# A change to a kernel

A Trainium2 kernel in raw Bass. Each change is traced through the code before it is run; then its result is given, and at the end why.

## The inputs

From the reference program:

~~~python
D_MODEL = 1024
BATCH = 1
SEQ = 512
DEPTH = 1
GRID_W = 64
CTX_LEN = 256
D_HYENA = 512
HYENA_ORDER = 2
FILTER_EMB = 33
FILTER_WIDTH = 64
FILTER_TARGET = 1e-2
FAST_DECAY_PCT = 0.3
SLOW_DECAY_PCT = 1.5
N_HEADS = 4
HEAD_DIM = 64
D_ATTN = N_HEADS * 2 * HEAD_DIM
ROPE_BASE = 10000.0
Q_BLOCK = 128
D_FF = ((8 * D_MODEL + 3 * 256 - 1) // (3 * 256)) * 256
EPS = 1e-6
OFF_Q = (HYENA_ORDER + 1) * D_HYENA
OFF_K = OFF_Q + D_ATTN
OFF_V = OFF_K + D_ATTN
OFF_G = OFF_V + D_ATTN
N_COLS = OFF_G + 2 * D_MODEL
DEPTH_2 = 2
N_MIXERS = 2
CHUNK = 128
GMLP_WIDTH = 2 * D_MODEL
GMLP_GROUPS = 8
GMLP_GROUP_DIM = GMLP_WIDTH // GMLP_GROUPS
FOX_HEAD_DIM = 64
FOX_HEADS = D_MODEL // FOX_HEAD_DIM
FOX_WIDTH = FOX_HEADS * FOX_HEAD_DIM
D_FF_2 = 4 * D_MODEL
N_GMLP = (DEPTH_2 + 1) // 2
N_FOX = DEPTH_2 // 2
RMS_EPS = 1e-6
LN_EPS = 1e-5
_drawn_inputs = setup_inputs
def setup_inputs(seed=0):
    out = dict(first_inputs(seed))
    for name, value in second_inputs(seed + 1).items():
        if name != "x":
            out[name + "_2"] = value
    return out
def setup_inputs(seed=0):
    import zlib
    import numpy as np
    out = dict(_drawn_inputs(seed))
    spreads = {}
    factors = {'g_mix_post': 2.955,
     'g_ffn_post': 3.081,
     'hy_conv_b': 8.0,
     'hy_f_b1': 3.416,
     'hy_f_b2': 2.826,
     'hy_f_freq': 8.0,
     'lambda_q1': 8.0,
     'lambda_k1': 8.0,
     'lambda_q2': 3.493,
     'att_subln_g': 4.174,
     'gmlp_ln_g_2': 7.426,
     'gmlp_ln_b_2': 7.322,
     'fox_q_g_2': 8.0,
     'fox_k_g_2': 8.0,
     'mix_norm_g_2': 3.221}
    for name, (base, spread) in spreads.items():
        noise = np.random.default_rng([zlib.crc32(name.encode()), seed]).standard_normal(out[name].shape)
        drawn = base * np.exp(spread * noise) if base else spread * noise
        out[name] = __import__('jax').numpy.asarray(drawn.astype(out[name].dtype))
    for name, factor in factors.items():
        out[name] = (out[name] * factor).astype(out[name].dtype)
    return out
~~~

## The kernel

This version passes the check below. Parts that the changes do not touch are left out, as marked.

~~~python
import math
from contextlib import ExitStack
import concourse.bass as bass
from concourse import mybir
F32 = mybir.dt.float32
F32R = mybir.dt.float32r
ALU = mybir.AluOpType
ACT = mybir.ActivationFunctionType
AX = mybir.AxisListType
P = 128
D = 1024
KD = D // P
L = 512
NT = L // P
CTX = 256
NKEY = L + CTX
KT = NKEY // P
HEADS = 4
HY = 512
HC = HY // P
FF = 2816
FC = FF // P
EPS = 1e-6
LN_EPS = 1e-5
LAM_INIT = 0.2
MAGIC = 12582912.0
RING = 4
ADA_T = 48
PHASES = [("hyena", 12, 12), ("qkv", 12, 12), ("mix", 24, 32), ("wout", 8, 8), ("gateup", 44, 44),
          ("down", 24, 8), ("g_in", 32, 32), ("g_out", 16, 8),
          ("up0a", 16, 16), ("dn0a", 16, 8), ("up0b", 16, 16), ("dn0b", 16, 8),
          ("fox", 32, 32), ("fox_out", 8, 8),
          ("up1a", 16, 16), ("dn1a", 16, 8), ("up1b", 16, 16), ("dn1b", 16, 8)]
TB, CB = {}, {}
_t, _c = 0, RING
for _n, _nt, _nc in PHASES:
    TB[_n], CB[_n] = _t, _c
    _t += _nt
    _c += _nc
TILES = _t
COLS, NCOLS = {}, 0
for _n, _w in [("g_mix_pre", 8), ("g_mix_post", 8), ("g_ffn_pre", 8), ("g_ffn_post", 8), ("b_ada", 96),
               ("conv_w", 36), ("conv_b", 12), ("subln", 1), ("ln_g", 16), ("ln_b", 16),
               ("mixn", 16), ("mlpn", 16), ("q_g", 1), ("k_g", 1), ("b_f", 1), ("c", 16),
               ("lam_q", 2), ("lam_k", 2), ("fb1", 1), ("fb2", 1), ("freq", 1)]:
    COLS[_n] = NCOLS
    NCOLS += _w
NORMS = ["mix_pre", "ctx", "mix_post", "ffn_pre", "ffn_post", "g_mix", "mlp0", "fox", "mlp1"]
def build(nc, a):
    ctx = ExitStack()
    with ctx:
        def sb(name, shape, dt=F32):
            return ctx.enter_context(nc.sbuf_tensor(name, shape, dt))
        def sem(name):
            return ctx.enter_context(nc.semaphore(name))
        def overlay(start, specs):
            with ExitStack() as s:
                if start:
                    s.enter_context(nc.sbuf_tensor(f"gap_{specs[0][0]}", [P, start // 4], F32))
                return [s.enter_context(nc.sbuf_tensor(n, sh, dt)) for n, sh, dt in specs]
        KB = 1024
        raw = [sb(f"w_raw{i}", [P, 8, P]) for i in range(RING)]
        whi = [sb(f"w_hi{i}", [P, 8, P], F32R) for i in range(RING)]
        wlo = [sb(f"w_lo{i}", [P, 8, P], F32R) for i in range(RING)]
        xT = sb("xT", [P, KD, L])
        cols = sb("cols", [P, NCOLS])
        ada = sb("ada", [P, ADA_T * 2])
        csil = sb("csil", [P, 16])
        ones = sb("ones", [P, P])
        ones_d = sb("ones_d", [P, P])
        ones_hd = sb("ones_hd", [P, P])
        blk64 = sb("blk64", [P, P])
        ident = sb("ident", [P, P])
        rot = sb("rot", [P, P])
        cmask = sb("cmask", [P, P])
        acol = sb("acol", [P, 64])
        small = sb("small", [P, 96])
        zcol = sb("zcol", [P, 1])
        epsc = sb("epsc", [P, 2])
        sq = [sb(f"sq{i}", [P, L]) for i in range(2)]
        tmp = [sb(f"tmp{i}", [P, L]) for i in range(2)]
        std = sb("std", [P, L])
        rstd = sb("rstd", [P, L])
        HB = 0
        BIG = 32 * KB
        hh, hl = overlay(HB, [("h_hi", [P, KD, L], F32R), ("h_lo", [P, KD, L], F32R)])
        fE, fO = overlay(HB, [("filt_e", [P, NT, 2 * HY], F32), ("filt_o", [P, NT, 2 * HY], F32)])
        (ff_out,) = overlay(HB, [("ff_out", [P, KD, L], F32)])
        (ghi,) = overlay(HB, [("gate_hi", [P, 16, L], F32R)])
        Gr0, Gs0, Gr1, Gs1 = overlay(BIG, [(n, [P, NT, HY], F32) for n in ("gr0", "gs0", "gr1", "gs1")])
        Gr, Gs = [Gr0, Gr1], [Gs0, Gs1]
        C0, S0, dec, fw3, zT, fw1, fw2, hd, targ, tn, fab = overlay(BIG + 32 * KB, [
            ("c_int", [P, NT, HY], F32), ("s_int", [P, NT, HY], F32), ("decay", [P, 5, HY], F32),
            ("fw3", [65, 2048], F32), ("zT", [33, L], F32), ("fw1", [33, 64], F32), ("fw2", [64, 64], F32),
            ("hd", [65, L], F32), ("targ", [64, L], F32), ("tn", [64, L], F32), ("fab", [P, 2, 2, HY], F32)])
        hb = overlay(BIG + 83 * KB, [("hbias", [1, 2, HY], F32)])[0]
        Cm, Sm, n0, n1, x2T, uT, pad0, pad1 = overlay(BIG + 32 * KB, [
            ("c_half", [P, NT, HY], F32), ("s_half", [P, NT, HY], F32), ("n0", [P, NT, HY], F32),
            ("n1", [P, NT, HY], F32), ("x2T", [P, HC, L], F32), ("uT", [P, 8, L], F32),
            ("pad0", [P, L + 2], F32), ("pad1", [P, L + 2], F32)])
        pads = [pad0, pad1]
        (pw,) = overlay(BIG + 72 * KB, [("pointwise", [P, 2, 4, L], F32)])
# ... lines 103 to 126 left out
        with ExitStack() as s:
            bank = [s.enter_context(nc.psum_tensor(f"bank{i}", [P, L], F32)) for i in range(8)]
        acc, aux = bank[0:4], bank[4:8]
        with ExitStack() as s:
            sc0, sc1, trT = (s.enter_context(nc.psum_tensor(n, [P, 2 * L], F32)) for n in ("scores0", "scores1", "weightsT"))
        scores = [sc0, sc1]
        w_landed = [sem(f"w_landed{i}") for i in range(RING)]
        w_hi, w_lo, w_used, ada_used, c_free = (sem(n) for n in ("w_hi", "w_lo", "w_used", "ada_used", "c_free"))
        d_cols, d_filt, d_dft, d_att, d_x, d_ws, d_wf, d_c, d_out, d_filt2 = (sem(n) for n in (
            "d_cols", "d_filt", "d_dft", "d_att", "d_x", "d_ws", "d_wf", "d_c", "d_out", "d_filt2"))
        consts, c_silu, ada_ready, lam_prod, lam_mm, lam_exp, lam_ready = (sem(n) for n in (
            "consts", "c_silu", "ada_ready", "lam_prod", "lam_mm", "lam_exp", "lam_ready"))
        f_mm, f_arg, f_sin, f_ab, f_eo, g_mm, g_used, f_dve, f_dec = (sem(n) for n in (
            "f_mm", "f_arg", "f_sin", "f_ab", "f_eo", "g_mm", "g_used", "f_dve", "f_dec"))
        nm_sq, nm_sum, nm_std, nm_rstd, nm_tmp, h_hi, h_lo, x_new = (sem(n) for n in (
            "nm_sq", "nm_sum", "nm_std", "nm_rstd", "nm_tmp", "h_hi_s", "h_lo_s", "x_new"))
        acol_ready = sem("acol_ready")
        hy_pad, hy_conv, hy_tr, hy_nat = (sem(n) for n in ("hy_pad", "hy_conv", "hy_tr", "hy_nat"))
# ... lines 145 to 163 left out
        x_sq, x_ss, x_std, x_qk, x_vt, x_vtr, x_vn, x_gt, x_s, x_mk, x_mx, x_p, x_rc, x_rd, x_pn, x_pt, x_pe, x_o, x_og, x_hi, x_lo = (
            sem(n) for n in ("x_sq", "x_ss", "x_std", "x_qk", "x_vt", "x_vtr", "x_vn", "x_gt", "x_s", "x_mk",
                             "x_mx", "x_p", "x_rc", "x_rd", "x_pn", "x_pt", "x_pe", "x_o", "x_og", "x_hi", "x_lo"))
        def col(name, k=0, n=1, rows=P):
            return cols[0:rows, COLS[name] + k:COLS[name] + k + n]
        ACOL = {"mix_pre": 0, "ctx": 8, "mix_post": 16, "ffn_pre": 24, "ffn_post": 32}
        def adac(part, k, which=0):
            m = (part * KD + k) * 2 + which
            return ada[:, m:m + 1]
# ... lines 173 to 185 left out
        def fox_steps(engine, step):
            step(0, None, 0)
            step(1, 0, 1)
            with engine.Fori(0, 3) as j:
                step(j * 2 + 2, j * 2 + 1, 0)
                step(j * 2 + 3, j * 2 + 2, 1)
            step(None, 7, 0)
        PRE = [n for n in NORMS if n not in ("mix_post", "ffn_post")]
        POST = ["mix_post", "ffn_post"]
        TAIL = "dn1b"
        block = ctx.enter_context(nc.Block())
        @block.sync
        def _(sp):
            sp.dma_start(cols[:], a["cols"]).then_inc(d_cols, 16)
            sp.dma_start(zT[:], a["zT"]).then_inc(d_filt, 16)
            sp.dma_start(fw1[:], a["fw1"]).then_inc(d_filt, 16)
            sp.dma_start(fw2[:], a["fw2"]).then_inc(d_filt, 16)
            sp.dma_start(fw3[:], a["fw3"]).then_inc(d_filt2, 16)
            sp.dma_start(dec[:], a["decay"]).then_inc(d_filt2, 16)
            sp.dma_start(hb[:], a["hbias"]).then_inc(d_filt2, 16)
            sp.dma_start(C0[:], a["dft"][0]).then_inc(d_filt2, 16)
            sp.dma_start(S0[:], a["dft"][1]).then_inc(d_filt2, 16)
            for s in range(RING):
                sp.dma_start(raw[s][:], a["w"][s:s + 1].rearrange("o p k n -> p (o k) n")).then_inc(w_landed[s], 16)
            with sp.Fori(1, ADA_T // RING) as i:
                for s in range(RING):
                    sp.wait_ge(ada_used, i * RING + (s - RING + 1))
                    sp.dma_start(raw[s][:], a["w"][bass.ds(i * RING + s, 1)].rearrange("o p k n -> p (o k) n")).then_inc(w_landed[s], 16)
            for s in range(RING):
                sp.wait_ge(ada_used, ADA_T - RING + s + 1)
                sp.dma_start(raw[s][:], a["w"][ADA_T + s:ADA_T + s + 1].rearrange("o p k n -> p (o k) n")).then_inc(w_landed[s], 16)
            with sp.Fori(1, TILES // RING) as i:
                for s in range(RING):
                    sp.wait_ge(w_lo, i * RING + (s - RING + 1))
                    sp.dma_start(raw[s][:], a["w"][bass.ds(i * RING + (s + ADA_T), 1)].rearrange("o p k n -> p (o k) n")).then_inc(w_landed[s], 16)
        @block.gpsimd
        def _(g):
            g.memset(ones[:], 1.0)
            g.memset(ones_d[:], 1.0 / D)
            g.memset(ones_hd[:], 1.0 / P)
            g.memset(zcol[:], 0.0)
            g.memset(epsc[:, 0:1], EPS)
            g.memset(epsc[:, 1:2], LN_EPS)
            g.memset(blk64[:], 0.0).then_inc(consts, 1)
            g.wait_ge(consts, 1)
            g.memset(blk64[0:64, 0:64], 1.0 / 64)
            g.memset(blk64[64:128, 64:128], 1.0 / 64).then_inc(consts, 1)
            with g.Fori(0, TB["g_in"] // RING) as i:
                for s in range(RING):
                    g.wait_ge(w_hi, i * RING + (s + 1))
                    g.tensor_tensor(wlo[s][:], raw[s][:], whi[s][:].bitcast(F32), ALU.subtract).then_inc(w_lo, 1)
            g.wait_ge(d_ws, 32)
            g.affine_select(out=wsT[:], in_=wsT[:], compare_op=ALU.is_ge, fill=0.0, base=0,
                            pattern=[[0, 8], [1, P]], channel_multiplier=-1).then_inc(gws, 1)
            with g.Fori(TB["g_in"] // RING, TILES // RING) as i:
                for s in range(RING):
                    g.wait_ge(w_hi, i * RING + (s + 1))
                    g.tensor_tensor(wlo[s][:], raw[s][:], whi[s][:].bitcast(F32), ALU.subtract).then_inc(w_lo, 1)
        @block.scalar
        def _(act):
            A = nc.scalar.activation
# ... lines 247 to 250 left out
            def one(ap):
                return ap.rearrange("p (o n) -> p o n", o=1)
            def hi_split(v, s, first=False):
                act.wait_ge(w_landed[s], v * 4 + (16 * (ADA_T // RING) + 16 - 4 * s))
                if not first:
                    act.wait_ge(w_used, v - (RING - 1))
                A(whi[s][:], raw[s][:], ACT.Copy).then_inc(w_hi, 1)
            roots = [0]
            def inverse_root(out, mean_square, done, eps=0, scale=1.0, W=L):
                A(std[:, 0:W], mean_square, ACT.Ln, bias=epsc[:, eps:eps + 1], scale=scale).then_inc(log_done, 1)
                roots[0] += 1
                act.wait_ge(log_done, roots[0])
                A(out, std[:, 0:W], ACT.Exp, scale=-0.5).then_inc(done, 1)
            def roots_table():
                act.preload_act_table_set("natural_log_exp_and_others")
            def norm_act(name):
                n = NORMS.index(name)
                act.wait_ge(nm_sum, n * KD + KD)
                W = norm_of(name)[5]
                inverse_root(rstd[:, 0:W], aux[3][:, 0:W], nm_std, W=W)
            def norm_apply_act(name):
                n = PRE.index(name)
                _, _, sh, hi_, _, W = norm_of(name)
                for k in range(KD):
                    act.wait_ge(nm_tmp, n * KD + k + 1)
                    A(hi_[:, k, :], tmp[k % 2][:, 0:W], ACT.Identity, bias=sh(k)).then_inc(h_hi, 1)
            act.wait_ge(d_cols, 16)
            A(csil[:], col("c", 0, 16), ACT.Silu).then_inc(c_silu, 1)
            for j in range(2):
                act.wait_ge(f_arg, j + 1)
                A(hd[0:64, :], tn[:], ACT.Sin).then_inc(f_sin, 1)
            roots_table()
            act.wait_ge(lam_mm, 1)
            A(small[:, 0:2], acc[1][:, 0:2], ACT.Exp).then_inc(lam_exp, 1)
            for q in range(8):
                o, f = q // 4, q % 4
                act.wait_ge(g_mm, q + 1)
                A(Gr[o][:, f, :], aux[2 * (q % 2)][:], ACT.Copy, scale=1.0 / HY)
                A(Gs[o][:, f, :], aux[2 * (q % 2) + 1][:], ACT.Copy, scale=1.0 / HY).then_inc(g_used, 1)
            act.wait_ge(g_mm, 8)
            act.dma_start(Cm[:], a["dft"][2]).then_inc(d_dft, 16)
# ... lines 292 to 296 left out
            for u in range(12):
# ... lines 298 to 302 left out
                if u == 0:
                    act.wait_ge(hy_pad, 1)
                if u >= 2:
                    act.wait_ge(hy_conv, u - 1)
# ... lines 307 to 311 left out
            for c in range(HC):
                act.wait_ge(hy_z, c + 1)
                A(zhi[:, c, :], tmp[c % 2][:], ACT.Copy).then_inc(hy_zhi, 1)
            act.wait_ge(hy_zlo, HC)
            act.dma_start(cxT[:], a["ctxT"]).then_inc(d_att, 16)
# ... lines 317 to 320 left out
            def v_natural(h):
                act.wait_ge(v_tr, h + 1)
                A(vN[:, h, 0:4, :], aux[2][:].rearrange("p (t n) -> p t n", t=4), ACT.Copy)
                A(vN[:, h, 4:6, :], aux[3][:, 0:CTX].rearrange("p (t n) -> p t n", t=2), ACT.Copy).then_inc(v_nat, 1)
# ... lines 325 to 434 left out
            def mlp_up(i, base, nbase):
                for s in range(RING):
                    v = i * RING + (base + s)
                    hi_split(v + 2, (s + 2) % RING)
                    act.wait_ge(w_used, v + 1)
                    A(sq[s % 2][:], acc[s][:], ACT.Relu).then_inc(c_free, 1)
                    act.wait_ge(m_rsq, i * RING + (nbase + s + 1))
                    A(mh[:, bass.ds(i * 4 + s, 1), :], tmp[s % 2][:].rearrange("p (o n) -> p o n", o=1), ACT.Copy).then_inc(m_rhi, 1)
            def mlp(layer, last):
                for half in range(2):
                    n = layer * 2 + half
                    with act.Fori(0, 4) as i:
                        mlp_up(i, TB[f"up{layer}{'ab'[half]}"], n * 16)
                    b = TB[f"dn{layer}{'ab'[half]}"]
                    for v in range(b, b + 16):
                        if v + 2 < TILES:
                            hi_split(v + 2, (v + 2) % RING)
# ... lines 452 to 470 left out
            def fox_act(g, a_, par):
# ... lines 472 to 476 left out
                def weights_out(n):
                    e, qi = n // 4, n % 4
                    act.wait_ge(x_pt, a_ * 8 + (n + 1))
                    A(fpT[:, e, 0:qi + 1, qi * P:(qi + 1) * P], aux[2][:, 0:(qi + 1) * P].rearrange("p (t n) -> p t n", n=P), ACT.Copy).then_inc(x_pe, 1)
                for n in range(8):
# ... lines 482 to 485 left out
                    if a_ is not None:
                        e, qi = n // 4, n % 4
                        W = (qi + 1) * P
# ... lines 489 to 525 left out
            def one_of(index):
                return bass.ds(index, 1)
# ... lines 528 to 540 left out
        def _(pe):
            mm = nc.tensor.matmul
            def tile(v, s, bank_, xh, xl, blocks=8, start=True, stop=True, last=True, first_block=0, free=None):
                pe.wait_ge(w_lo, v + 1)
                if free is not None:
                    pe.wait_ge(c_free, free)
                for k in range(blocks):
                    b = first_block + k
                    m1 = mm(bank_, whi[s][:, b, :], xh[k], start=start and k == 0, stop=False)
                    mm(bank_, whi[s][:, b, :], xl[k], start=False, stop=False)
                    m1 = mm(bank_, wlo[s][:, b, :], xh[k], start=False, stop=stop and k == blocks - 1)
                if last:
                    m1.then_inc(w_used, 1)
            def chunks(t, n0, n1):
                return [t[:, k, :] for k in range(n0, n1)]
            def norm_pe(name):
                n = NORMS.index(name)
                W = norm_of(name)[5]
                for k in range(KD):
                    pe.wait_ge(nm_sq, n * KD + k + 1)
                    mm(aux[3][:, 0:W], ones_d[:], sq[k % 2][:, 0:W], start=k == 0, stop=k == KD - 1).then_inc(nm_sum, 1)
            H = (chunks(hh, 0, KD), chunks(hl, 0, KD))
            pe.wait_ge(d_filt, 48)
            mm(aux[0][0:64, :], fw1[:], zT[:], start=True, stop=True).then_inc(f_mm, 1)
            pe.wait_ge(consts, 2)
            pe.wait_ge(lam_prod, 1)
            mm(acc[1][:, 0:2], ones[0:64, :], small[0:64, 4:6], start=True, stop=True).then_inc(lam_mm, 1)
            pe.wait_ge(f_sin, 1)
            mm(aux[1][0:64, :], fw2[:], hd[0:64, :], start=True, stop=True).then_inc(f_mm, 1)
            pe.wait_ge(f_sin, 2)
            pe.wait_ge(d_filt2, 80)
# ... lines 572 to 583 left out
                    pe.wait_ge(g_used, q - 1)
                for r, (mat, src) in enumerate(((C0, fE), (S0, fO))):
                    for t in range(NT):
                        m1 = mm(aux[2 * (q % 2) + r][:], mat[:, t, f * P:(f + 1) * P], src[:, t, o * HY:(o + 1) * HY],
                                start=t == 0, stop=t == NT - 1)
                m1.then_inc(g_mm, 1)
            pe.wait_ge(c_silu, 1)
            with pe.Fori(0, ADA_T // RING) as i:
                for s in range(RING):
                    pe.wait_ge(w_landed[s], i * 16 + 16)
                    for k in range(KD):
                        m1 = mm(acc[0][:, bass.ds(i * 8 + 2 * s, 2)], raw[s][:, k, :], csil[:, 2 * k:2 * k + 2],
                                start=k == 0, stop=k == KD - 1)
                    m1.then_inc(ada_used, 1)
            pe.wait_ge(g_used, 8)
            norm_pe("mix_pre")
            pe.wait_ge(h_lo, KD)
            pe.wait_ge(c_free, RING)
            for u in range(12):
                tile(u, u % 4, acc[u % 4][:], *H, free=CB["hyena"] + u - 3)
# ... lines 604 to 636 left out
            def rotate(u):
                pe.wait_ge(c_free, CB["qkv"] + u + 1)
                if u:
                    pe.wait_ge(q_done, u)
                mm(aux[2][:], rot[:], qe[:, u % 2, 0:L], start=True, stop=True).then_inc(q_rot, 1)
            def v_transposes(h):
                pe.wait_ge(c_free, CB["qkv"] + h + 9)
                pe.wait_ge(kv_ev, h + 5)
                if h == 0:
                    pe.wait_ge(q_done, 8)
                else:
                    pe.wait_ge(v_nat, h)
                for t in range(KT):
                    b = aux[2] if t < 4 else aux[3]
                    m1 = nc.tensor.transpose(b[:, (t % 4) * P:(t % 4 + 1) * P], qe[:, h % 2, t * P:(t + 1) * P], ident[:])
                m1.then_inc(v_tr, 1)
# ... lines 653 to 674 left out
                def score(qi):
                    for m in range(2):
                        n = (h * NT + qi) * 2 + m
                        if n >= 2:
                            pe.wait_ge(a_p, n - 1)
                        r = slice(64 * m, 64 * m + 64)
                        mm(scores[m][:, 0:L], qT[r, h, qi * P:(qi + 1) * P], kT[r, h, 0:L], start=True, stop=True)
                        mm(scores[m][:, L:NKEY], qT[r, h, qi * P:(qi + 1) * P], kT[r, h, L:NKEY], start=True, stop=True).then_inc(a_s, 1)
                def weights_t(qi):
                    n = h * NT + qi
                    pe.wait_ge(a_cm, n + 1)
                    if n:
                        pe.wait_ge(a_ev, n)
                    for t in range(KT):
                        m1 = nc.tensor.transpose(trT[:, t * P:(t + 1) * P], pp[:, qi % 2, 0, t * P:(t + 1) * P], ident[:])
                    m1.then_inc(a_tr, 1)
# ... lines 691 to 739 left out
            def g_in(first):
                with pe.Fori(0, 4) as i:
                    for s in range(4):
                        tile(i * 4 + (TB["g_in"] + first + s), s, acc[s][:], *H, free=i * 4 + (CB["g_in"] + first + s - 3))
# ... lines 744 to 755 left out
            def spatial(c):
                pe.wait_ge(gvn, c + 1)
                if c >= 4:
                    pe.wait_ge(gta, c - 3)
                for t in range(NT):
                    m1 = mm(acc[c % 4][:, t * P:(t + 1) * P], vn[:, c % 2, t * P:(t + 1) * P], wsT[:, c // 2, :], start=True, stop=True)
                m1.then_inc(gsp, 1)
# ... lines 763 to 774 left out
            def wide(name, xh, xl):
                with pe.Fori(0, 2) as i:
                    for cc in range(4):
                        for part in range(2):
                            tile(i * 8 + (TB[name] + 2 * cc + part), (2 * cc + part) % 4, acc[cc][:], chunks(xh, 8 * part, 8 * part + 8),
                                 chunks(xl, 8 * part, 8 * part + 8), start=part == 0, stop=part == 1,
                                 free=i * 4 + (CB[name] + cc - 3) if part == 0 else None)
            wide("g_out", ghi, glo)
            def mlp(layer):
                for half in range(2):
                    up, dn = f"up{layer}{'ab'[half]}", f"dn{layer}{'ab'[half]}"
                    pe.wait_ge(c_free, CB[up])
                    with pe.Fori(0, 4) as i:
                        for s in range(4):
                            tile(i * 4 + (TB[up] + s), s, acc[s][:], *H, free=i * 4 + (CB[up] + s - 3))
                    pe.wait_ge(c_free, CB[dn])
                    pe.wait_ge(m_rlo, 16 * (layer * 2 + half + 1))
                    wide(dn, mh, ml)
# ... lines 793 to 806 left out
                def half(n):
                    s, part = n // 2, n % 2
                    if part == 0 and not (isinstance(g, int) and g == 0):
                        freed, count = ((x_qk, g * 2 - 1), (x_qk, g * 2), (x_vt, g), (x_gt, g))[s]
                        pe.wait_ge(freed, count)
                    if n == 6:
                        pe.wait_ge(x_std, g * 2 + 2)
                    tile(g * RING + (TB["fox"] + s), s, acc[s][:], chunks(hh, 4 * part, 4 * part + 4), chunks(hl, 4 * part, 4 * part + 4),
                         blocks=4, first_block=4 * part, start=part == 0, stop=part == 1, last=part == 1)
                def score(n):
                    e, qi = n // 4, n % 4
                    if n == 0:
                        pe.wait_ge(x_qk, a_ * 2 + 2)
                        pe.wait_ge(d_crow[ap_], a_ * 32 + (64 if ap_ == 0 else 32))
                    if n >= 2:
                        pe.wait_ge(x_p, a_ * 8 + (n - 1))
                    mm(aux[qi % 2][:, 0:(qi + 1) * P], qa[:, ap_, e, qi * P:(qi + 1) * P], ka[:, ap_, e, 0:(qi + 1) * P],
                       start=True, stop=True).then_inc(x_s, 1)
                def weights_t(n):
                    e, qi = n // 4, n % 4
                    pe.wait_ge(x_pn, a_ * 8 + (n + 1))
                    if n:
                        pe.wait_ge(x_pe, a_ * 8 + n)
                    for t in range(qi + 1):
                        m1 = nc.tensor.transpose(aux[2][:, t * P:(t + 1) * P], fp[:, qi % 2, t * P:(t + 1) * P], ident[:])
                    m1.then_inc(x_pt, 1)
                def out(e):
                    pe.wait_ge(x_pe, a_ * 8 + (4 * e + 4))
                    if g is not None:
                        pe.wait_ge(x_std, g * 2 + 1) if e == 0 else pe.wait_ge(x_vn, g + 1)
                    r = slice(64 * e, 64 * e + 64)
                    for t in range(NT):
                        m1 = mm(aux[3][r, t * P:L], fvn[:, ap_, t, r], fpT[:, e, t, t * P:L], start=t == 0, stop=t == NT - 1)
                    m1.then_inc(x_o, 1)
# ... lines 841 to 879 left out
        def _(v):
            V = nc.vector
            TT = V.tensor_tensor
            STT = V.scalar_tensor_tensor
            step = [0]
            def then(ins):
                step[0] += 1
                ins.then_inc(v_step, 1)
                v.wait_ge(v_step, step[0])
            def one(ap):
                return ap.rearrange("p (o n) -> p o n", o=1)
            def norm_dve(name):
                n = NORMS.index(name)
                src, W = norm_of(name)[0], norm_of(name)[5]
                for k in range(KD):
                    if k >= 2:
                        v.wait_ge(nm_sum, n * KD + k - 1)
                    TT(sq[k % 2][:, 0:W], src[:, k, 0:W], src[:, k, 0:W], ALU.mult).then_inc(nm_sq, 1)
                v.wait_ge(nm_std, n + 1)
            def norm_apply(name):
                n = PRE.index(name)
                src, g, sh, hi_, lo_, W = norm_of(name)
                def lo_of(k):
                    v.wait_ge(h_hi, n * KD + k + 1)
                    STT(out=lo_[:, k, :], in0=tmp[k % 2][:, 0:W], scalar=sh(k), in1=hi_[:, k, :].bitcast(F32), op0=ALU.add,
                        op1=ALU.subtract).then_inc(h_lo, 1)
                for k in range(KD):
                    if k >= 2:
                        lo_of(k - 2)
                        v.wait_ge(h_lo, n * KD + k - 1)
                    STT(out=tmp[k % 2][:, 0:W], in0=src[:, k, :], scalar=g(k), in1=rstd[:, 0:W], op0=ALU.mult, op1=ALU.mult).then_inc(nm_tmp, 1)
                lo_of(KD - 2)
                lo_of(KD - 1)
                v.wait_ge(h_lo, n * KD + KD)
            def residual(name):
                src, g = norm_of(name)[0:2]
                for k in range(KD):
                    then(STT(out=tmp[k % 2][:], in0=src[:, k, :], scalar=g(k), in1=rstd[:], op0=ALU.mult, op1=ALU.mult))
                    m1 = TT(xT[:, k, :], xT[:, k, :], tmp[k % 2][:], ALU.add)
                    if k == KD - 1:
                        then(m1)
            V.memset(hd[64:65, :], 1.0)
            V.memset(pad0[:, 0:1], 0.0)
            V.memset(pad0[:, L + 1:L + 2], 0.0)
            V.memset(pad1[:, 0:1], 0.0)
            V.memset(pad1[:, L + 1:L + 2], 0.0).then_inc(hy_pad, 1)
            v.wait_ge(d_cols, 16)
            TT(small[0:64, 4:6], col("lam_q", 0, 2, 64), col("lam_k", 0, 2, 64), ALU.mult).then_inc(lam_prod, 1)
            TT(small[:, 6:7], col("subln"), col("subln"), ALU.bypass) if False else None
            V.tensor_scalar(small[:, 6:7], col("subln"), 1.0 - LAM_INIT, None, ALU.mult)
            V.tensor_scalar(small[:, 7:8], col("q_g"), 0.125, None, ALU.mult)
            for j in range(2):
                v.wait_ge(f_mm, j + 1)
                then(V.tensor_scalar(targ[:], aux[j][0:64, :], col(("fb1", "fb2")[j], rows=64), col("freq", rows=64), ALU.add, ALU.mult))
                then(V.tensor_scalar(tn[:], targ[:], 1.0 / (2 * math.pi), MAGIC, ALU.mult, ALU.add))
                then(V.tensor_scalar(tn[:], tn[:], -MAGIC, None, ALU.add))
                then(STT(out=targ[:], in0=tn[:], scalar=-6.28125, in1=targ[:], op0=ALU.mult, op1=ALU.add))
                then(STT(out=targ[:], in0=tn[:], scalar=-(2 * math.pi - 6.28125), in1=targ[:], op0=ALU.mult, op1=ALU.add))
                V.tensor_scalar(tn[:], targ[:], 3.1415925, -3.1415925, ALU.min, ALU.max).then_inc(f_arg, 1)
            v.wait_ge(lam_exp, 1)
            then(TT(small[:, 2:3], small[:, 1:2], small[:, 0:1], ALU.subtract))
            then(V.tensor_scalar(small[:, 3:4], small[:, 2:3], -LAM_INIT, None, ALU.add))
            v.wait_ge(d_filt2, 80)
            for p in range(8):
                o, t = p // 4, p % 4
                v.wait_ge(f_ab, p + 1)
                TT(fab[:, p % 2, 0, :], aux[2 * (p % 2)][:], dec[:, t, :], ALU.mult)
                m1 = TT(fab[:, p % 2, 1, :], aux[2 * (p % 2) + 1][:], dec[:, 4 if t == 0 else t, :], ALU.mult)
                m1.then_inc(f_dec, 1)
                v.wait_ge(f_dec, p + 1)
                TT(fO[:, t, o * HY:(o + 1) * HY], fab[:, p % 2, 0, :], fab[:, p % 2, 1, :], ALU.subtract)
                m1 = TT(fE[:, t, o * HY:(o + 1) * HY], fab[:, p % 2, 0, :], fab[:, p % 2, 1, :], ALU.add)
                if t == 0:
                    then(m1)
                    m1 = TT(fE[0:1, 0, o * HY:(o + 1) * HY], fE[0:1, 0, o * HY:(o + 1) * HY], hb[:, o, :], ALU.add)
                m1.then_inc(f_eo, 1)
            v.wait_ge(ada_used, ADA_T)
            m1 = TT(ada[:], acc[0][:, 0:2 * ADA_T], col("b_ada", 0, 96), ALU.add)
            m1.then_inc(c_free, RING)
            v.wait_ge(c_free, RING)
            am = ada[:].rearrange("p (m w) -> p m w", w=2)
            STT(out=acol[:, 0:8], in0=am[:, 8:16, 0], scalar=1.0, in1=col("g_mix_pre", 0, 8), op0=ALU.add, op1=ALU.mult)
            STT(out=acol[:, 8:16], in0=am[:, 8:16, 1], scalar=1.0, in1=col("g_mix_pre", 0, 8), op0=ALU.add, op1=ALU.mult)
            TT(acol[:, 16:24], am[:, 16:24, 0], col("g_mix_post", 0, 8), ALU.mult)
            STT(out=acol[:, 24:32], in0=am[:, 32:40, 0], scalar=1.0, in1=col("g_ffn_pre", 0, 8), op0=ALU.add, op1=ALU.mult)
            then(TT(acol[:, 32:40], am[:, 40:48, 0], col("g_ffn_post", 0, 8), ALU.mult))
            v.wait_ge(d_x, 64)
            v.wait_ge(consts, 2)
            norm_dve("mix_pre")
            norm_apply("mix_pre")
            for u in range(12):
                v.wait_ge(c_free, CB["hyena"] + u + 1)
                p = pads[u % 2]
# ... lines 973 to 975 left out
                then(STT(out=tmp[1][:], in0=p[:, 1:L + 1], scalar=w(1), in1=tmp[0][:], op0=ALU.mult, op1=ALU.add))
                STT(out=dst, in0=p[:, 2:L + 2], scalar=w(2), in1=tmp[1][:], op0=ALU.mult, op1=ALU.add).then_inc(hy_conv, 1)
            v.wait_ge(hy_nat, 8)
            def z_lo(c):
                v.wait_ge(hy_zhi, c + 1)
                TT(zlo[:, c, :], tmp[c % 2][:], zhi[:, c, :].bitcast(F32), ALU.subtract).then_inc(hy_zlo, 1)
            for o in range(2):
                for f in range(4):
# ... lines 984 to 994 left out
                for t in range(NT):
# ... lines 996 to 998 left out
                    else:
                        if t >= 2:
                            z_lo(t - 2)
                            v.wait_ge(hy_zlo, t - 1)
                        TT(tmp[t % 2][:], acc[t][:], x2T[:, t, :], ALU.mult).then_inc(hy_z, 1)
            z_lo(2)
            z_lo(3)
# ... lines 1006 to 1049 left out
            def evacuate(name, dst, n_tiles, add=False):
                with v.Fori(0, 2) as i:
                    for s in range(4):
                        v.wait_ge(w_used, i * (4 * n_tiles) + (TB[name] + n_tiles * (s + 1)))
                        d = dst[:, bass.ds(i * 4 + s, 1), :]
                        if add:
                            TT(d, one(acc[s][:]), d, ALU.add).then_inc(c_free, 1)
                        else:
                            V.tensor_copy(d, one(acc[s][:])).then_inc(c_free, 1)
                v.wait_ge(c_free, CB[name] + 8)
# ... lines 1060 to 1084 left out
            def g_lo(c):
                v.wait_ge(ghis, c + 1)
                TT(glo[:, c, :], gt[:, c % 2, 1, :], ghi[:, c, :].bitcast(F32), ALU.subtract).then_inc(glos, 1)
# ... lines 1088 to 1100 left out
            def mlp(layer):
                for half in range(2):
                    n = 16 * (layer * 2 + half)
                    with v.Fori(0, 4) as i:
                        for s in range(4):
                            v.wait_ge(c_free, i * 4 + (CB[f"up{layer}{'ab'[half]}"] + s + 1))
                            TT(tmp[s % 2][:], sq[s % 2][:], sq[s % 2][:], ALU.mult).then_inc(m_rsq, 1)
                            v.wait_ge(m_rhi, i * 4 + (n + s + 1))
                            TT(ml[:, bass.ds(i * 4 + s, 1), :], one(tmp[s % 2][:]), mh[:, bass.ds(i * 4 + s, 1), :].bitcast(F32),
                               ALU.subtract).then_inc(m_rlo, 1)
                    evacuate(f"dn{layer}{'ab'[half]}", xT, 2, add=True)
# ... lines 1112 to 1123 left out
            def fox_dve(g, a_, par):
                ap_ = 1 - par
                def head_out(e):
                    if e == 0:
                        v.wait_ge(x_sg, a_ + 1)
                    v.wait_ge(x_o, a_ * 2 + (e + 1))
                    r = slice(64 * e, 64 * e + 64)
                    TT(fog[r, :], aux[3][r, :], fsg[r, ap_, :], ALU.mult).then_inc(x_og, 1)
                def normalize(s):
                    rs = (std, rstd)[s]
                    v.wait_ge(x_std, g * 2 + (s + 1))
                    for e in range(2):
                        r = slice(64 * e, 64 * e + 64)
                        g_ = small[r, 7:8] if s == 0 else cols[r, COLS["k_g"]:COLS["k_g"] + 1]
                        m1 = STT(out=(qa, ka)[s][0:64, par, e, :], in0=acc[s][r, :], scalar=g_, in1=rs[r, :], op0=ALU.mult, op1=ALU.mult)
                    m1.then_inc(x_qk, 1)
                    v.wait_ge(x_qk, g * 2 + (s + 1))
                for n in range(8):
                    if a_ is not None:
                        e, qi = n // 4, n % 4
                        W = (qi + 1) * P
# ... lines 1145 to 1177 left out
def _tables(np):
# ... lines 1179 to 1205 left out
    return {n: np.ascontiguousarray(x.astype(np.float32)) for n, x in out.items()}
def _blocks(np, w):
    k, m = w.shape
    return w.reshape(k // P, P, m // P, P).transpose(2, 1, 0, 3)
def _layout(np, x):
    w_in = _blocks(np, x["w_in"][0])
    gate, up = _blocks(np, x["w_ffn_gate"][0]), _blocks(np, x["w_ffn_up"][0])
    hy_up, att_up = _blocks(np, x["w_hy_up"][0]), _blocks(np, x["w_att_up"][0])
    down = _blocks(np, x["w_ffn_down"][0])
    g_in, g_out = _blocks(np, x["gmlp_w_in_2"][0]), _blocks(np, x["gmlp_w_out_2"][0])
    fox = _blocks(np, x["fox_w_in_2"][0][:, :4096])
    n = ADA_T + TILES
    w = np.zeros((n, P, 8, P), np.float32)
    w[:ADA_T] = _blocks(np, x["w_ada"][0])
    w[ADA_T:ADA_T + 24] = w_in[:24]
    b = ADA_T + TB["mix"]
    w[b:b + 24:3] = w_in[24:32]
    w[b + 1:b + 24:3] = w_in[32:40]
    w[b + 2:b + 24:3, :, :4] = hy_up
    w[b + 2:b + 24:3, :, 4:] = att_up
# ... lines 1226 to 1237 left out
    def wide(name, m):
        b = ADA_T + TB[name]
        w[b:b + 16:2] = m[:, :, :8]
        w[b + 1:b + 16:2] = m[:, :, 8:]
# ... lines 1242 to 1253 left out
    cols = np.zeros((P, NCOLS), np.float32)
    def put(name, v, off=0, rows=P):
        v = np.asarray(v).reshape(-1, rows).T
        cols[:rows, COLS[name] + off:COLS[name] + off + v.shape[1]] = v
    for name in ("g_mix_pre", "g_mix_post", "g_ffn_pre", "g_ffn_post"):
        put(name, x[name][0])
    c0 = COLS["b_ada"]
    cols[:, c0:c0 + 96:2] = cols[:, c0 + 1:c0 + 96:2] = x["b_ada"][0].reshape(48, P).T
    put("conv_w", x["hy_conv_w"][0])
    put("conv_b", x["hy_conv_b"][0])
    put("subln", x["att_subln_g"][0])
    put("ln_g", x["gmlp_ln_g_2"][0])
    put("ln_b", x["gmlp_ln_b_2"][0])
    put("mixn", x["mix_norm_g_2"])
    put("mlpn", x["mlp_norm_g_2"])
    for name, src in (("q_g", "fox_q_g_2"), ("k_g", "fox_k_g_2")):
        cols[:64, COLS[name]] = cols[64:, COLS[name]] = x[src][0]
    put("b_f", x["fox_b_f_2"][0], rows=16)
    c0 = COLS["c"]
    cols[:, c0:c0 + 16:2] = x["c"][0].reshape(8, P).T
    cols[:, c0 + 1:c0 + 16:2] = x["c_ctx"].reshape(8, P).T
    for j in (1, 2):
        put("lam_q", x[f"lambda_q{j}"][0], j - 1, 64)
        put("lam_k", x[f"lambda_k{j}"][0], j - 1, 64)
    put("fb1", x["hy_f_b1"][0], rows=64)
    put("fb2", x["hy_f_b2"][0], rows=64)
    put("freq", x["hy_f_freq"][0], rows=64)
    def chunked(m):
        return np.ascontiguousarray(m.T.reshape(-1, P, m.shape[0]).transpose(1, 0, 2))
    return {
        "w": w, "cols": cols, "xT": chunked(x["x"][0]), "ctxT": chunked(x["ctx"][0]),
        "fw1": x["hy_f_w1"][0], "fw2": x["hy_f_w2"][0], "fw3": np.concatenate([x["hy_f_w3"][0], x["hy_f_b3"]]),
        "hbias": x["hy_bias"],
        "ws": np.ascontiguousarray(x["gmlp_w_s_2"][0].transpose(2, 0, 1)),
        "bs": np.ascontiguousarray(np.broadcast_to(x["gmlp_b_s_2"], (P, 8, P))),
        "wf": np.ascontiguousarray(x["fox_w_in_2"][0][:, 4096:].reshape(KD, P, 16).transpose(1, 0, 2)),
    }
def kernel(**inputs):
    import numpy as np
    import concourse.bacc as bacc
# ... lines 1294 to 1298 left out
    for n, v in arrays.items():
        given[f"in_{n}"] = np.ascontiguousarray(v)
        args[n] = nc.dram_tensor(f"in_{n}", v.shape, F32, kind="ExternalInput").ap()
    args["scratch"] = nc.dram_tensor("scratch", (2, 16, L), F32, kind="Internal").ap()
    args["out"] = nc.dram_tensor("out", (P, KD, L), F32, kind="ExternalOutput").ap()
# ... lines 1304 to 1307 left out
~~~

## The check

Each version is built for the chip and then run in the instruction-level simulator with its race detector on. The run must end, and the outputs must be finite and agree with the reference within bounds. A version can fail by a data race, a semaphore race, a deadlock, NaN or inf, wrong values, a read of memory that it has not written, or a refusal by the build. The simulator fills memory that was never written with NaN and refuses most reads of bytes that still belong to an earlier tile. The race detector takes semaphore waits and drains, with what follows from them, as order. Queue order serves between TensorE's matmuls and transposes, except in the row-tile case below; on another engine it does not order a compute instruction's write after an earlier compute instruction's read, whatever the distance. It also counts as data races, when nothing orders them, two engines on one PSUM bank and 32-partition quadrant, reads included; two matmuls from different row tiles of one tiling mode into one bank and quadrant; and two Pool instructions in which different Q7 cores both read or both write the same 16 partitions, the cores being counted from each operand's start partition. A wait on an engine's compute instruction covers its earlier compute instructions. Most reads of SBUF or PSUM bytes last written under another tensor's name are refused, padding included.

## Change 1, to the kernel above

~~~diff
--- before.py
+++ after.py
@@ -26,6 +26,7 @@
 MAGIC = 12582912.0
 RING = 4
 ADA_T = 48
+ADA_P = 1
 PHASES = [("hyena", 12, 12), ("qkv", 12, 12), ("mix", 24, 32), ("wout", 8, 8), ("gateup", 44, 44),
           ("down", 24, 8), ("g_in", 32, 32), ("g_out", 16, 8),
           ("up0a", 16, 16), ("dn0a", 16, 8), ("up0b", 16, 16), ("dn0b", 16, 8),
@@ -39,9 +40,9 @@
     _c += _nc
 TILES = _t
 COLS, NCOLS = {}, 0
-for _n, _w in [("g_mix_pre", 8), ("g_mix_post", 8), ("g_ffn_pre", 8), ("g_ffn_post", 8), ("b_ada", 96),
+for _n, _w in [("g_mix_pre", 8), ("g_mix_post", 8), ("g_ffn_pre", 8), ("g_ffn_post", 8), ("b_ada", 48),
                ("conv_w", 36), ("conv_b", 12), ("subln", 1), ("ln_g", 16), ("ln_b", 16),
-               ("mixn", 16), ("mlpn", 16), ("q_g", 1), ("k_g", 1), ("b_f", 1), ("c", 16),
+               ("mixn", 16), ("mlpn", 16), ("q_g", 1), ("k_g", 1), ("b_f", 1),
                ("lam_q", 2), ("lam_k", 2), ("fb1", 1), ("fb2", 1), ("freq", 1)]:
     COLS[_n] = NCOLS
     NCOLS += _w
@@ -65,7 +66,6 @@
         xT = sb("xT", [P, KD, L])
         cols = sb("cols", [P, NCOLS])
         ada = sb("ada", [P, ADA_T * 2])
-        csil = sb("csil", [P, 16])
         ones = sb("ones", [P, P])
         ones_d = sb("ones_d", [P, P])
         ones_hd = sb("ones_hd", [P, P])
@@ -77,10 +77,12 @@
         small = sb("small", [P, 96])
         zcol = sb("zcol", [P, 1])
         epsc = sb("epsc", [P, 2])
-        sq = [sb(f"sq{i}", [P, L]) for i in range(2)]
-        tmp = [sb(f"tmp{i}", [P, L]) for i in range(2)]
+        work = sb("work", [P, 4, L])
+        sq = [work[:, i, :] for i in range(2)]
+        tmp = [work[:, 2 + i, :] for i in range(2)]
         std = sb("std", [P, L])
         rstd = sb("rstd", [P, L])
+        cvec = work[:].rearrange("p (w a) n -> p w (a n)", w=2)
         HB = 0
         BIG = 32 * KB
         hh, hl = overlay(HB, [("h_hi", [P, KD, L], F32R), ("h_lo", [P, KD, L], F32R)])
@@ -93,7 +95,7 @@
             ("c_int", [P, NT, HY], F32), ("s_int", [P, NT, HY], F32), ("decay", [P, 5, HY], F32),
             ("fw3", [65, 2048], F32), ("zT", [33, L], F32), ("fw1", [33, 64], F32), ("fw2", [64, 64], F32),
             ("hd", [65, L], F32), ("targ", [64, L], F32), ("tn", [64, L], F32), ("fab", [P, 2, 2, HY], F32)])
-        hb = overlay(BIG + 83 * KB, [("hbias", [1, 2, HY], F32)])[0]
+        hb, prod = overlay(BIG + 83 * KB, [("hbias", [1, 2, HY], F32), ("ada_prod", [P, D], F32)])
         Cm, Sm, n0, n1, x2T, uT, pad0, pad1 = overlay(BIG + 32 * KB, [
             ("c_half", [P, NT, HY], F32), ("s_half", [P, NT, HY], F32), ("n0", [P, NT, HY], F32),
             ("n1", [P, NT, HY], F32), ("x2T", [P, HC, L], F32), ("uT", [P, 8, L], F32),
@@ -134,6 +136,7 @@
         w_hi, w_lo, w_used, ada_used, c_free = (sem(n) for n in ("w_hi", "w_lo", "w_used", "ada_used", "c_free"))
         d_cols, d_filt, d_dft, d_att, d_x, d_ws, d_wf, d_c, d_out, d_filt2 = (sem(n) for n in (
             "d_cols", "d_filt", "d_dft", "d_att", "d_x", "d_ws", "d_wf", "d_c", "d_out", "d_filt2"))
+        d_cvec = sem("d_cvec")
         consts, c_silu, ada_ready, lam_prod, lam_mm, lam_exp, lam_ready = (sem(n) for n in (
             "consts", "c_silu", "ada_ready", "lam_prod", "lam_mm", "lam_exp", "lam_ready"))
         f_mm, f_arg, f_sin, f_ab, f_eo, g_mm, g_used, f_dve, f_dec = (sem(n) for n in (
@@ -197,6 +200,7 @@
         @block.sync
         def _(sp):
             sp.dma_start(cols[:], a["cols"]).then_inc(d_cols, 16)
+            sp.dma_start(cvec, a["cvec"]).then_inc(d_cvec, 16)
             sp.dma_start(zT[:], a["zT"]).then_inc(d_filt, 16)
             sp.dma_start(fw1[:], a["fw1"]).then_inc(d_filt, 16)
             sp.dma_start(fw2[:], a["fw2"]).then_inc(d_filt, 16)
@@ -274,8 +278,9 @@
                 for k in range(KD):
                     act.wait_ge(nm_tmp, n * KD + k + 1)
                     A(hi_[:, k, :], tmp[k % 2][:, 0:W], ACT.Identity, bias=sh(k)).then_inc(h_hi, 1)
+            act.wait_ge(d_cvec, 16)
+            A(cvec, cvec, ACT.Silu).then_inc(c_silu, 1)
             act.wait_ge(d_cols, 16)
-            A(csil[:], col("c", 0, 16), ACT.Silu).then_inc(c_silu, 1)
             for j in range(2):
                 act.wait_ge(f_arg, j + 1)
                 A(hd[0:64, :], tn[:], ACT.Sin).then_inc(f_sin, 1)
@@ -587,14 +592,6 @@
                         m1 = mm(aux[2 * (q % 2) + r][:], mat[:, t, f * P:(f + 1) * P], src[:, t, o * HY:(o + 1) * HY],
                                 start=t == 0, stop=t == NT - 1)
                 m1.then_inc(g_mm, 1)
-            pe.wait_ge(c_silu, 1)
-            with pe.Fori(0, ADA_T // RING) as i:
-                for s in range(RING):
-                    pe.wait_ge(w_landed[s], i * 16 + 16)
-                    for k in range(KD):
-                        m1 = mm(acc[0][:, bass.ds(i * 8 + 2 * s, 2)], raw[s][:, k, :], csil[:, 2 * k:2 * k + 2],
-                                start=k == 0, stop=k == KD - 1)
-                    m1.then_inc(ada_used, 1)
             pe.wait_ge(g_used, 8)
             norm_pe("mix_pre")
             pe.wait_ge(h_lo, KD)
@@ -919,13 +916,8 @@
                     if k == KD - 1:
                         then(m1)
             V.memset(hd[64:65, :], 1.0)
-            V.memset(pad0[:, 0:1], 0.0)
-            V.memset(pad0[:, L + 1:L + 2], 0.0)
-            V.memset(pad1[:, 0:1], 0.0)
-            V.memset(pad1[:, L + 1:L + 2], 0.0).then_inc(hy_pad, 1)
             v.wait_ge(d_cols, 16)
             TT(small[0:64, 4:6], col("lam_q", 0, 2, 64), col("lam_k", 0, 2, 64), ALU.mult).then_inc(lam_prod, 1)
-            TT(small[:, 6:7], col("subln"), col("subln"), ALU.bypass) if False else None
             V.tensor_scalar(small[:, 6:7], col("subln"), 1.0 - LAM_INIT, None, ALU.mult)
             V.tensor_scalar(small[:, 7:8], col("q_g"), 0.125, None, ALU.mult)
             for j in range(2):
@@ -939,8 +931,21 @@
             v.wait_ge(lam_exp, 1)
             then(TT(small[:, 2:3], small[:, 1:2], small[:, 0:1], ALU.subtract))
             then(V.tensor_scalar(small[:, 3:4], small[:, 2:3], -LAM_INIT, None, ALU.add))
+            am = ada[:].rearrange("p (m w) -> p m w", w=2)
+            def modulation(t0, t1):
+                for t in range(t0, t1):
+                    v.wait_ge(w_landed[t % RING], 16 * (t // RING) + 16)
+                    for which in range(2 if t < 16 else 1):
+                        m1 = STT(out=prod[:], in0=raw[t % RING][:].rearrange("p k n -> p (k n)"), scalar=1.0, in1=cvec[:, which, :],
+                                 op0=ALU.mult, op1=ALU.mult, accum_out=am[:, t, which:which + 1])
+                        if which == 0 and t < 16:
+                            then(m1)
+                    m1.then_inc(ada_used, 1)
+                    v.wait_ge(ada_used, t + 1)
+            v.wait_ge(c_silu, 1)
             v.wait_ge(d_filt2, 80)
             for p in range(8):
+                modulation(p * ADA_P, (p + 1) * ADA_P)
                 o, t = p // 4, p % 4
                 v.wait_ge(f_ab, p + 1)
                 TT(fab[:, p % 2, 0, :], aux[2 * (p % 2)][:], dec[:, t, :], ALU.mult)
@@ -953,16 +958,19 @@
                     then(m1)
                     m1 = TT(fE[0:1, 0, o * HY:(o + 1) * HY], fE[0:1, 0, o * HY:(o + 1) * HY], hb[:, o, :], ALU.add)
                 m1.then_inc(f_eo, 1)
-            v.wait_ge(ada_used, ADA_T)
-            m1 = TT(ada[:], acc[0][:, 0:2 * ADA_T], col("b_ada", 0, 96), ALU.add)
-            m1.then_inc(c_free, RING)
+            modulation(ADA_P * 8, ADA_T)
+            TT(am[:, :, 0], am[:, :, 0], col("b_ada", 0, 48), ALU.add)
+            TT(am[:, 0:16, 1], am[:, 0:16, 1], col("b_ada", 0, 16), ALU.add).then_inc(c_free, RING)
             v.wait_ge(c_free, RING)
-            am = ada[:].rearrange("p (m w) -> p m w", w=2)
             STT(out=acol[:, 0:8], in0=am[:, 8:16, 0], scalar=1.0, in1=col("g_mix_pre", 0, 8), op0=ALU.add, op1=ALU.mult)
             STT(out=acol[:, 8:16], in0=am[:, 8:16, 1], scalar=1.0, in1=col("g_mix_pre", 0, 8), op0=ALU.add, op1=ALU.mult)
             TT(acol[:, 16:24], am[:, 16:24, 0], col("g_mix_post", 0, 8), ALU.mult)
             STT(out=acol[:, 24:32], in0=am[:, 32:40, 0], scalar=1.0, in1=col("g_ffn_pre", 0, 8), op0=ALU.add, op1=ALU.mult)
             then(TT(acol[:, 32:40], am[:, 40:48, 0], col("g_ffn_post", 0, 8), ALU.mult))
+            V.memset(pad0[:, 0:1], 0.0)
+            V.memset(pad0[:, L + 1:L + 2], 0.0)
+            V.memset(pad1[:, 0:1], 0.0)
+            V.memset(pad1[:, L + 1:L + 2], 0.0).then_inc(hy_pad, 1)
             v.wait_ge(d_x, 64)
             v.wait_ge(consts, 2)
             norm_dve("mix_pre")
@@ -1216,7 +1224,7 @@
     fox = _blocks(np, x["fox_w_in_2"][0][:, :4096])
     n = ADA_T + TILES
     w = np.zeros((n, P, 8, P), np.float32)
-    w[:ADA_T] = _blocks(np, x["w_ada"][0])
+    w[:ADA_T] = x["w_ada"][0].T.reshape(ADA_T, P, 8, P)
     w[ADA_T:ADA_T + 24] = w_in[:24]
     b = ADA_T + TB["mix"]
     w[b:b + 24:3] = w_in[24:32]
@@ -1257,8 +1265,7 @@
         cols[:rows, COLS[name] + off:COLS[name] + off + v.shape[1]] = v
     for name in ("g_mix_pre", "g_mix_post", "g_ffn_pre", "g_ffn_post"):
         put(name, x[name][0])
-    c0 = COLS["b_ada"]
-    cols[:, c0:c0 + 96:2] = cols[:, c0 + 1:c0 + 96:2] = x["b_ada"][0].reshape(48, P).T
+    put("b_ada", x["b_ada"][0])
     put("conv_w", x["hy_conv_w"][0])
     put("conv_b", x["hy_conv_b"][0])
     put("subln", x["att_subln_g"][0])
@@ -1269,9 +1276,6 @@
     for name, src in (("q_g", "fox_q_g_2"), ("k_g", "fox_k_g_2")):
         cols[:64, COLS[name]] = cols[64:, COLS[name]] = x[src][0]
     put("b_f", x["fox_b_f_2"][0], rows=16)
-    c0 = COLS["c"]
-    cols[:, c0:c0 + 16:2] = x["c"][0].reshape(8, P).T
-    cols[:, c0 + 1:c0 + 16:2] = x["c_ctx"].reshape(8, P).T
     for j in (1, 2):
         put("lam_q", x[f"lambda_q{j}"][0], j - 1, 64)
         put("lam_k", x[f"lambda_k{j}"][0], j - 1, 64)
@@ -1284,6 +1288,7 @@
         "w": w, "cols": cols, "xT": chunked(x["x"][0]), "ctxT": chunked(x["ctx"][0]),
         "fw1": x["hy_f_w1"][0], "fw2": x["hy_f_w2"][0], "fw3": np.concatenate([x["hy_f_w3"][0], x["hy_f_b3"]]),
         "hbias": x["hy_bias"],
+        "cvec": np.ascontiguousarray(np.broadcast_to(np.stack([x["c"][0], x["c_ctx"].reshape(-1)]), (P, 2, D))),
         "ws": np.ascontiguousarray(x["gmlp_w_s_2"][0].transpose(2, 0, 1)),
         "bs": np.ascontiguousarray(np.broadcast_to(x["gmlp_b_s_2"], (P, 8, P))),
         "wf": np.ascontiguousarray(x["fox_w_in_2"][0][:, 4096:].reshape(KD, P, 16).transpose(1, 0, 2)),
~~~

### Trace

1. The hunks, in order.
- `ADA_P = 1` is a new constant.
- `b_ada` goes from 96 to 48 columns and `c` (16) leaves `COLS`.
- `csil` is gone.
- `sq`, `tmp` become slices of one `work` `[P,4,L]`. `cvec` is a view of all of it as `[P,2,1024]`.
- `hb` is joined by `prod` `[P,1024]` in the overlay at `BIG + 83 KB`.
- Semaphore `d_cvec` is added, and SP loads `cvec`.
- ACT applies Silu to `cvec` in place, and the `d_cols` wait follows it.
- The PE ada loop is removed, with its `c_silu` and `w_landed` waits.
- The four pad memsets move after the ada work. A dead line goes.
- `modulation` is new on DVE, called in the eight filter trips and again for the rest.
- The bias add is split in two.
- On the host: `w[:ADA_T]` layout, `b_ada`, `c`, `cvec`.

2. Space. `work` takes 4*2048 = 8192 bytes, the same as two `sq` and two `tmp`. `cols` shrinks by 64 words and `csil` by 16. The `prod` overlay ends at BIG+83+4+4 = BIG+91 KB, while `pad1` already ends a little past BIG+92 KB. The peak therefore does not rise.

3. Does `prod` hit live bytes? It covers BIG+87 to BIG+91. The filter overlay runs C0 32-40, S0 40-48, dec 48-58, fw3 58-66, zT 66-68, fw1 and fw2 to 68.5, hd to 70.5, targ to 72.5, tn to 74.5, fab to 82.5. `hb` is 83-87. None of them meets `prod`. The later overlay has Cm 32-40, Sm 40-48, n0 48-56, n1 56-64, x2T 64-72, uT 72-88, pad0 from 88 to just over 90, and pad1 onward. So `prod` shares bytes with the end of uT, with pad0 and with the start of pad1.

4. Pads. Left at the top, the border zeros at pad0 column 0 would be overwritten by `prod`. They now follow `modulation(ADA_P * 8, ADA_T)`, whose last trip ends in `v.wait_ge(ada_used, t + 1)`, so the final `prod` write is complete before the memsets. ACT's interior writes follow `act.wait_ge(hy_pad, 1)` at u == 0, and the increment sits on the fourth memset, which covers the other three. `uT` is filled later, after DVE has passed this point. The left-out overlays (lines 103 to 126) cannot be checked here.

5. Could the later `hy_pad` deadlock? DVE reaches it after `f_ab`, `c_silu`, `w_landed` and `c_free`. ACT gives `c_silu` first of all, before any wait on DVE. PE gives `f_ab` before its hyena tiles. None of these needs `hy_pad`, so no cycle forms.

6. Weight ring. For t=0, DVE waits `w_landed[0]` for 16. For t=4 it waits for 32, and SP loads that tile (i=1, s=0) after `ada_used >= 1`, which trip t=0 gave. For t=7, SP needs 4+3-3 = 4, given by t=3. For t=47 the slot is 3 and the wait 16*11+16 = 192; SP's load needed 44+0 = 44, given by t=43. The first main tile into slot 3 waits for 48. Each slot has one DMA in flight, so no partial counts mix. `hi_split(0, 0)` waits for 16*12+16 = 208, which still means 12 ada loads plus one.

7. Call coverage: p = 0..7 does tiles 0..7, then 8..47, 48 in all. `ada_used` ends at 48, as SP expects.

8. Order inside `modulation`. For t < 16 the first STT writes `prod` and `am[:, t, 0]`, and `then(m1)` completes it before the second writes `prod`. The second carries `ada_used` and is waited for. For t >= 16 only which = 0 runs, with the same wait. Every WAW on `prod` is closed by a wait.

9. Operands. `in0` is raw, flattened to `[P,1024]`; `in1` is `cvec[:, which, :]`, `[P,1024]`; both are fp32 in SBUF and start at partition 0, so no quadrant mismatch arises. The accumulator target is `[P,1]` fp32. The Trainium skill's Vector engine page, in its section on two Vector instructions with no wait between them, treats an op with an accumulator output as a main instruction plus an accumulator read; the completion wait covers both here. It does not say which reduction an STT accumulator applies. A sum is the intended meaning, and no printed line contradicts it.

10. `cvec` against `sq` and `tmp`. The DMA writes `work`, ACT waits `d_cvec` 16, writes in place and increments `c_silu`, and DVE waits `c_silu` 1 before reading. The first printed writes of `sq` are in `norm_dve("mix_pre")`, after `ada_used` 48. Apart from the Silu on `cvec`, the printed ACT compute before that writes `hd`, `small`, `Gr` and `Gs`, none of them `work`. The tensor name is `work` throughout, so no foreign-name read arises. Slices of an AP such as `sq[k % 2][:, 0:W]` are the same kind of indexing as `am[:, 8:16, 0]`.

11. Bias add. `TT(am[:, :, 0], ...)` touches even words and `TT(am[:, 0:16, 1], ...)` odd words, so they share no element. The increment of 4 on the second covers the first, and DVE waits `c_free` RING before `acol` is formed. All accumulator writes were complete by `ada_used` 48.

12. Are odd words of `ada` for m >= 16 read while unwritten? `acol` reads `am[:, 8:16, 1]` only. With which = 1, shift part 0 has m = k, 0..7. The bias add reads `am[:, 0:16, 1]`, and every other printed read of `ada` uses index 0. `norm_of` is partly left out, but a context norm needs only shift and scale.

13. Removed PE block. The waits lost are `c_silu` and `w_landed`, both of which guarded only the removed matmuls. acc[0] is next written by tile 0 after `pe.wait_ge(c_free, RING)`. `norm_pe` still waits `g_used` 8 and `nm_sq`. Does DVE writing `hl` over filter bytes stay ordered? It passes `nm_std`, which ACT gives after all `g_mm` waits.

14. Host values. `w_ada[0].T.reshape(48,128,8,128)` puts W[k*128+n, t*128+p] at [t,p,k,n], and flattening k,n gives d, matching `cvec[p, w, d]` = c[d]. The output index t*128+p matches `put("b_ada", ...)`, which gives b[m*128+p]. `c_ctx` flattens to 1024 for index 1. Silu comes before the product, as before.

15. Weighing. No printed line yields a race, a cycle or a wrong index. The riskiest new access is `prod` over the pad and uT bytes, closed by `v.wait_ge(ada_used, t + 1)` ahead of the moved memsets. What remains is the accumulator's reduction and how finely the detector sees interleaved `am` columns. The version is expected to pass.

Verdict before the run: it passes the check (chance of passing: 85 in 100).

### Result

The version passed the check.

## Why change 1 passed

A near version read memory that it had not written, or went out of bounds:

~~~text
RuntimeError: Attempt to read data for sbuf tensor pad0 (id: 68) accessed memory that's potentially conflicting with
  - ada_prod (line 61, 
~~~

From that version to this one:

~~~diff
--- before.py
+++ after.py
@@ -917,8 +917,4 @@
                         then(m1)
             V.memset(hd[64:65, :], 1.0)
-            V.memset(pad0[:, 0:1], 0.0)
-            V.memset(pad0[:, L + 1:L + 2], 0.0)
-            V.memset(pad1[:, 0:1], 0.0)
-            V.memset(pad1[:, L + 1:L + 2], 0.0).then_inc(hy_pad, 1)
             v.wait_ge(d_cols, 16)
             TT(small[0:64, 4:6], col("lam_q", 0, 2, 64), col("lam_k", 0, 2, 64), ALU.mult).then_inc(lam_prod, 1)
@@ -972,4 +968,8 @@
             STT(out=acol[:, 24:32], in0=am[:, 32:40, 0], scalar=1.0, in1=col("g_ffn_pre", 0, 8), op0=ALU.add, op1=ALU.mult)
             then(TT(acol[:, 32:40], am[:, 40:48, 0], col("g_ffn_post", 0, 8), ALU.mult))
+            V.memset(pad0[:, 0:1], 0.0)
+            V.memset(pad0[:, L + 1:L + 2], 0.0)
+            V.memset(pad1[:, 0:1], 0.0)
+            V.memset(pad1[:, L + 1:L + 2], 0.0).then_inc(hy_pad, 1)
             v.wait_ge(d_x, 64)
             v.wait_ge(consts, 2)
~~~

The easiest place to break was the new `ada_prod` tensor. `hb` fills BIG+83 to BIG+87 KB, so `prod` takes BIG+87 to BIG+91 KB. `pad0` starts at BIG+88 KB and `pad1` just over 2 KB later. Both border columns of `pad0` and the left one of `pad1` therefore lie inside `prod`; the right one of `pad1` lies past it.

The borders are zeroed once, and the convolution later reads them, for example through `p[:, 2:L + 2]`. In the near version the four memsets stood at the top of the Vector stream, before every `modulation` call. The products then overwrote three borders, and nothing zeroed them again. The message says so: a read of `pad0` met bytes last held by `ada_prod`. The reading instruction is not named; likely it is a convolution step on Vector.

Here the memsets follow the last `modulation`, whose `v.wait_ge(ada_used, t + 1)` completes each product write. The scalar engine fills the interiors only after `act.wait_ge(hy_pad, 1)`, so it cannot come before them either. In the kernel before the change no `prod` existed, so early zeroing was safe.

The deciding rule, that most reads of bytes last written under another tensor's name are refused, comes from the check and the message. By the code's addresses, product values would also stand in for the zeros on a chip; not run.

The trace in hindsight. The forecast was right. Step 4 decided it, on the overlap that step 3 worked out: borders zeroed early would be lost under `prod`, and the moved memsets follow the final awaited product. Its recounts hold, among them 44 for the last load, 192 for its landing and 208 for the first main tile. One remark in step 12 is wrong: it calls `norm_of` partly left out, but no line of its definition is printed. The pass settles the doubts of step 9 about the accumulator's reduction and of step 15 about interleaved `am` columns, in the simulator only. Step 9 rested partly on a guess about the sum, step 12 on the unprinted `norm_of`, and step 4 left the unseen overlays open.

To carry over. When a change places a new scratch tensor in an overlay, list every later tensor on the same bytes and check that anything set once in them, such as zero borders, is written after the scratch's last completed write.
